# Retention state traffic: four in-place slots for the sample states, and a separate staging buffer for the prompt state

A Trainium2 kernel in raw Bass, reviewed for correctness before it was run.

## The reference

~~~python
import math
import jax
import jax.numpy as jnp
from jax import lax
import numpy as np
D_MODEL = 1024
BATCH = 1
SEQ = 512
DEPTH = 2
DEC_BATCH = 8
DEC_SEQ = 4
PAST_LEN = 1024
PAGE_SIZE = 128
N_RET_LAYERS = DEPTH // 2
N_ATTN_LAYERS = DEPTH - N_RET_LAYERS
RET_HEADS = 4
RET_DK = D_MODEL // RET_HEADS
RET_DV = 2 * D_MODEL // RET_HEADS
RET_CHUNK = 128
N_HEADS = 16
N_KV_HEADS = 4
HEAD_DIM = 64
GROUP = N_HEADS // N_KV_HEADS
WINDOW = 128
D_FF = ((8 * D_MODEL // 3 + 255) // 256) * 256
ROPE_THETA = 10000.0
EPS = 1e-6
NEG_INF = -1e30
kernel_name = "yoco_retention_swa_sink_decoder_step"
def _rms(x, g):
    xf = x.astype(jnp.float32)
    y = xf * lax.rsqrt(jnp.mean(xf * xf, axis=-1, keepdims=True) + EPS)
    return (y * g.astype(jnp.float32)).astype(x.dtype)
def _rope(x, pos):
    d = x.shape[-1]
    half = d // 2
    inv = 1.0 / (ROPE_THETA ** (jnp.arange(half, dtype=jnp.float32) / half))
    ang = pos.astype(jnp.float32)[:, None] * inv[None, :]
    cos = jnp.cos(ang)[None, :, None, :]
    sin = jnp.sin(ang)[None, :, None, :]
    xf = x.astype(jnp.float32)
    x1, x2 = xf[..., :half], xf[..., half:]
    return jnp.concatenate([x1 * cos - x2 * sin, x2 * cos + x1 * sin], axis=-1).astype(x.dtype)
def _ret_log_decay():
    return jnp.log(1.0 - 2.0 ** (-5.0 - jnp.arange(RET_HEADS, dtype=jnp.float32)))
def _retention(q, k, v, s0, chunk):
    B, L, H, DK = q.shape
    DV = v.shape[-1]
    n = L // chunk
    lg = _ret_log_decay()
    idx = jnp.arange(chunk, dtype=jnp.float32)
    rel = idx[:, None] - idx[None, :]
    dmask = jnp.where(rel >= 0, jnp.exp(lg[:, None, None] * jnp.maximum(rel, 0.0)), 0.0)
    q_dec = jnp.exp(lg[:, None] * (idx + 1.0)).T[None, :, :, None]
    k_dec = jnp.exp(lg[:, None] * (chunk - 1.0 - idx)).T[None, :, :, None]
    c_dec = jnp.exp(lg * chunk)[None, :, None, None]
    def to_chunks(t):
        return t.astype(jnp.float32).reshape(B, n, chunk, H, t.shape[-1]).transpose(1, 0, 2, 3, 4)
    def step(s, inp):
        qc, kc, vc = inp
        scores = jnp.einsum('bihd,bjhd->bhij', qc, kc) * dmask[None]
        inner = jnp.einsum('bhij,bjhe->bihe', scores, vc)
        cross = jnp.einsum('bihd,bhde->bihe', qc, s) * q_dec
        s_new = s * c_dec + jnp.einsum('bjhd,bjhe->bhde', kc * k_dec, vc)
        return s_new, inner + cross
    s_fin, out = lax.scan(step, s0.astype(jnp.float32), (to_chunks(q), to_chunks(k), to_chunks(v)))
    out = out.transpose(1, 0, 2, 3, 4).reshape(B, L, H, DV)
    return out, s_fin
def _retention_layer(x, pos, s0, ln, w_in, w_out, chunk):
    B, L, _ = x.shape
    h = _rms(x, ln)
    proj = h @ w_in
    dq = RET_HEADS * RET_DK
    dv = RET_HEADS * RET_DV
    q = proj[..., :dq].reshape(B, L, RET_HEADS, RET_DK)
    k = proj[..., dq:2 * dq].reshape(B, L, RET_HEADS, RET_DK)
    v = proj[..., 2 * dq:2 * dq + dv].reshape(B, L, RET_HEADS, RET_DV)
    gate = proj[..., 2 * dq + dv:]
    q = _rope(q, pos)
    k = _rope(k, pos) * (RET_DK ** -0.5)
    o, s_fin = _retention(q, k, v, s0, chunk)
    mu = jnp.mean(o, axis=-1, keepdims=True)
    var = jnp.mean(jnp.square(o - mu), axis=-1, keepdims=True)
    o = ((o - mu) * lax.rsqrt(var + EPS)).reshape(B, L, dv).astype(x.dtype)
    return (jax.nn.silu(gate) * o) @ w_out, s_fin
def _swiglu(x, ln, w_in, w_out):
    h = _rms(x, ln) @ w_in
    a, b = h[..., :D_FF], h[..., D_FF:]
    return (jax.nn.silu(a) * b) @ w_out
def _shared_kv(x, pos, ln_kv, w_kv, k_norm):
    B, L, _ = x.shape
    kv = _rms(x, ln_kv) @ w_kv
    dk = N_KV_HEADS * HEAD_DIM
    k = kv[..., :dk].reshape(B, L, N_KV_HEADS, HEAD_DIM)
    v = kv[..., dk:].reshape(B, L, N_KV_HEADS, HEAD_DIM)
    k = _rope(_rms(k, k_norm), pos)
    return k, v
def _sink_attend(q, k, v, mask, sink):
    s = jnp.einsum('...qhgd,...khd->...hgqk', q.astype(jnp.float32), k.astype(jnp.float32)) * (HEAD_DIM ** -0.5)
    s = jnp.where(mask, s, NEG_INF)
    sk = sink.astype(jnp.float32)[:, :, None, None]
    m = jnp.maximum(jnp.max(s, axis=-1, keepdims=True), sk)
    p = jnp.exp(s - m)
    denom = jnp.sum(p, axis=-1, keepdims=True) + jnp.exp(sk - m)
    o = jnp.einsum('...hgqk,...khd->...qhgd', p / denom, v.astype(jnp.float32))
    return o.astype(q.dtype)
def _band_blocks(t):
    B, L = t.shape[:2]
    tb = t.reshape(B, L // WINDOW, WINDOW, t.shape[2], t.shape[3])
    prev = jnp.pad(tb, ((0, 0), (1, 0), (0, 0), (0, 0), (0, 0)))[:, :-1]
    return jnp.concatenate([prev, tb], axis=2)
def _window_layer(x, pos, kk, vv, mask, ln, w_q, q_norm, sink, w_o, banded):
    B, L, _ = x.shape
    q = (_rms(x, ln) @ w_q).reshape(B, L, N_HEADS, HEAD_DIM)
    q = _rope(_rms(q, q_norm), pos)
    if banded:
        q = q.reshape(B, L // WINDOW, WINDOW, N_KV_HEADS, GROUP, HEAD_DIM)
    else:
        q = q.reshape(B, L, N_KV_HEADS, GROUP, HEAD_DIM)
    o = _sink_attend(q, kk, vv, mask, sink.reshape(N_KV_HEADS, GROUP))
    return o.reshape(B, L, N_HEADS * HEAD_DIM) @ w_o
def _forward(x, pos, ret_s0, win_k, win_v, ln_ret, w_ret_in, w_ret_out, ln_ffn, w_ffn_in, w_ffn_out,
             ln_kv, w_kv, k_norm, ln_attn, w_q, q_norm, sinks, w_o):
    B, L, _ = x.shape
    banded = win_k is None
    chunk = math.gcd(L, RET_CHUNK)
    ret_states = []
    kk = vv = mask = None
    k_rows = v_rows = None
    for layer in range(DEPTH):
        if layer < N_RET_LAYERS:
            y, s = _retention_layer(x, pos, ret_s0[layer], ln_ret[layer], w_ret_in[layer], w_ret_out[layer], chunk)
            ret_states.append(s)
            x = x + y
        else:
            if layer == N_RET_LAYERS:
                k_new, v_new = _shared_kv(x, pos, ln_kv, w_kv, k_norm)
                if banded:
                    nb = L // WINDOW
                    kk, vv = _band_blocks(k_new), _band_blocks(v_new)
                    qi = jnp.arange(WINDOW)
                    kj = jnp.arange(2 * WINDOW) - WINDOW
                    rel = qi[:, None] - kj[None, :]
                    band = (rel >= 0) & (rel < WINDOW)
                    kabs = jnp.arange(nb)[:, None] * WINDOW + kj[None, :]
                    mask = (band[None] & (kabs >= 0)[:, None, :])[:, None, None]
                    w_keep = min(WINDOW, L)
                    k_rows, v_rows = k_new[:, -w_keep:], v_new[:, -w_keep:]
                else:
                    wc = win_k.shape[1]
                    kk = jnp.concatenate([win_k.astype(k_new.dtype), k_new], axis=1)
                    vv = jnp.concatenate([win_v.astype(v_new.dtype), v_new], axis=1)
                    kpos = jnp.concatenate([PAST_LEN - wc + jnp.arange(wc), pos])
                    rel = pos[:, None] - kpos[None, :]
                    mask = (rel >= 0) & (rel < WINDOW)
                    k_rows, v_rows = kk[:, -wc:], vv[:, -wc:]
            j = layer - N_RET_LAYERS
            x = x + _window_layer(x, pos, kk, vv, mask, ln_attn[j], w_q[j], q_norm[j], sinks[j], w_o[j], banded)
        x = x + _swiglu(x, ln_ffn[layer], w_ffn_in[layer], w_ffn_out[layer])
    return x, jnp.stack(ret_states), k_rows, v_rows
def setup_inputs(seed: int = 0) -> dict:
    key = jax.random.key(seed)
    ks = jax.random.split(key, 20)
    f32 = jnp.float32
    res = (2.0 * DEPTH) ** -0.5
    w_cache = min(WINDOW, PAST_LEN)
    nrm = lambda k, shape, s: jax.random.normal(k, shape, f32) * s
    return {
        "x_prompt": nrm(ks[0], (BATCH, SEQ, D_MODEL), 1.0),
        "x_sample": nrm(ks[1], (DEC_BATCH, DEC_SEQ, D_MODEL), 1.0),
        "state_ret": nrm(ks[2], (N_RET_LAYERS, DEC_BATCH, RET_HEADS, RET_DK, RET_DV), 0.1),
        "cache_k": nrm(ks[3], (DEC_BATCH, w_cache, N_KV_HEADS, HEAD_DIM), 1.0),
        "cache_v": nrm(ks[4], (DEC_BATCH, w_cache, N_KV_HEADS, HEAD_DIM), 1.0),
        "ln_ret": 1.0 + nrm(ks[5], (N_RET_LAYERS, D_MODEL), 0.02),
        "w_ret_in": nrm(ks[6], (N_RET_LAYERS, D_MODEL, 2 * RET_HEADS * RET_DK + 2 * RET_HEADS * RET_DV), D_MODEL ** -0.5),
        "w_ret_out": nrm(ks[7], (N_RET_LAYERS, RET_HEADS * RET_DV, D_MODEL), res * (RET_HEADS * RET_DV) ** -0.5),
        "ln_ffn": 1.0 + nrm(ks[8], (DEPTH, D_MODEL), 0.02),
        "w_ffn_in": nrm(ks[9], (DEPTH, D_MODEL, 2 * D_FF), D_MODEL ** -0.5),
        "w_ffn_out": nrm(ks[10], (DEPTH, D_FF, D_MODEL), res * D_FF ** -0.5),
        "ln_kv": 1.0 + nrm(ks[11], (D_MODEL,), 0.02),
        "w_kv": nrm(ks[12], (D_MODEL, 2 * N_KV_HEADS * HEAD_DIM), D_MODEL ** -0.5),
        "k_norm": 1.0 + nrm(ks[13], (HEAD_DIM,), 0.02),
        "ln_attn": 1.0 + nrm(ks[14], (N_ATTN_LAYERS, D_MODEL), 0.02),
        "w_q": nrm(ks[15], (N_ATTN_LAYERS, D_MODEL, N_HEADS * HEAD_DIM), D_MODEL ** -0.5),
        "q_norm": 1.0 + nrm(ks[16], (N_ATTN_LAYERS, HEAD_DIM), 0.02),
        "sinks": nrm(ks[17], (N_ATTN_LAYERS, N_HEADS), 0.5),
        "w_o": nrm(ks[18], (N_ATTN_LAYERS, N_HEADS * HEAD_DIM, D_MODEL), res * (N_HEADS * HEAD_DIM) ** -0.5),
    }
def reference(x_prompt, x_sample, state_ret, cache_k, cache_v, ln_ret, w_ret_in, w_ret_out, ln_ffn, w_ffn_in,
              w_ffn_out, ln_kv, w_kv, k_norm, ln_attn, w_q, q_norm, sinks, w_o):
    B, L, _ = x_prompt.shape
    T = x_sample.shape[1]
    s0_prompt = jnp.zeros((N_RET_LAYERS, B, RET_HEADS, RET_DK, RET_DV), jnp.float32)
    y_prompt, state_ret_prompt, cache_k_prompt, cache_v_prompt = _forward(
        x_prompt, jnp.arange(L), s0_prompt, None, None, ln_ret, w_ret_in, w_ret_out, ln_ffn, w_ffn_in,
        w_ffn_out, ln_kv, w_kv, k_norm, ln_attn, w_q, q_norm, sinks, w_o)
    y_sample, state_ret_sample, cache_k_sample, cache_v_sample = _forward(
        x_sample, PAST_LEN + jnp.arange(T), state_ret, cache_k, cache_v, ln_ret, w_ret_in, w_ret_out, ln_ffn,
        w_ffn_in, w_ffn_out, ln_kv, w_kv, k_norm, ln_attn, w_q, q_norm, sinks, w_o)
    return (y_prompt, y_sample, state_ret_prompt, state_ret_sample, cache_k_prompt, cache_v_prompt,
            cache_k_sample, cache_v_sample)
_drawn_inputs = setup_inputs
def setup_inputs(seed=0):
    import zlib
    import numpy as np
    out = dict(_drawn_inputs(seed))
    spreads = {}
    factors = {'ln_ffn': 5.123,
     'ln_kv': 7.949,
     'k_norm': 7.92,
     'ln_attn': 31.042,
     'q_norm': 26.661,
     'sinks': 200.0}
    for name, (base, spread) in spreads.items():
        noise = np.random.default_rng([zlib.crc32(name.encode()), seed]).standard_normal(out[name].shape)
        drawn = base * np.exp(spread * noise) if base else spread * noise
        out[name] = jnp.asarray(drawn.astype(out[name].dtype))
    for name, factor in factors.items():
        out[name] = (out[name] * factor).astype(out[name].dtype)
    return out
~~~

## The kernel before

This version passed the check below.

Parts that the change does not touch are left out, as marked.

~~~python
from contextlib import ExitStack
import numpy as np
import concourse.bass as bass
from concourse import mybir
F32 = mybir.dt.float32
F32R = mybir.dt.float32r
ACT = mybir.ActivationFunctionType
ALU = mybir.AluOpType
AX = mybir.AxisListType
P = 128
D = 1024
KT = D // P
B, TD = 8, 4
NS_TOK = B * TD
SEQ = 512
NCH = SEQ // P
T = NS_TOK + SEQ
HT = T // 2
RH, DK, DV = 4, 256, 512
FF = 2816
NH, NKV, HD = 16, 4, 64
GROUP = NH // NKV
PAST, WIN = 1024, 128
BLK = KT * P
ROUNDS = (8, 8, 6)
assert sum(ROUNDS) * P == FF
RET_BLOCKS = 16
RET_FIRST = 4
N_FFN0 = RH * RET_BLOCKS
FFN_BLOCKS = sum(2 * p + KT for p in ROUNDS)
N_ATT = N_FFN0 + FFN_BLOCKS
N_FFN1 = N_ATT + 4 + 8 + 8
NB = N_FFN1 + FFN_BLOCKS
C_IDENT, C_ONES, C_ONES64, C_ROT = 0, 128, 256, 384
C_REP4 = 512
C_KDEC = C_REP4 + P
C_KDECS = C_KDEC + 16
C_G4 = C_KDECS + 4
C_BMASK = C_G4 + 4
C_EPS = C_BMASK + 8
C_SEL = C_EPS + 1
C_TS = C_SEL + 4 * 32
C_MASK = C_TS + 4 * 32
NC_FIX = C_MASK + 256
G_RET, G_FFN0, G_FFN1, G_KV, G_ATT, G_KN, G_QN = 0, 8, 16, 24, 32, 40, 41
G_SINK = 42
G_SINKS = G_SINK + NH
NG = G_SINKS + NKV
A_Q, A_K, A_V = 0, 1088, 2176
A_VC = 0
A_GATE = 0
A_ST, A_KTOK = 4736, 6016
A_O = 4736
A_SS, A_SIN, A_SOUT, A_CROSS = 7040, 7072, 9120, 11168
A_TMP = 11680
A_DEC, A_COS, A_SIN_T = 12768, 13280, 13824
A_SEL, A_GATE_S, A_O_S = 14368, 14400, 14528
ARENA = 15168
A_HID = 0
A_QT, A_KTT, A_VT, A_COSA, A_SINA = 0, 4352, 5440, 6720, 7264
A_KCT, A_VCACHE, A_NRM, A_SMASK = 7808, 9856, 11904, 14080
A_KC = (11904, 12928)
A_S, A_PT = (11904, 12960), 6720
A_PS, A_PPT = (7808, 8832, 11904), (12960, 9856)
QMW = 1056
V_BANKS = (2, 3, 6, 7, 0)
KTR_BANKS, KREP_BANK = (1, 4), 5
S_AT = ((1, 0), (4, 0), (5, 0), (4, 384))
SS_BANK, SS_COL = 5, 256
VREP_BANK, PST_BANK = 1, 6
O_BANKS = (4, 5, 2, 3)
GATE_PAIR, CROSS_BANK, VAR_BANK = 0, 2, 3
UPD_PAIRS = (2, 3)
QK_PAIRS = (2, 1, 0, 2)
SO_BANK, SOT_BANK = 6, 6
OUT_PAIRS = ((1, 3), (0, 2))
class Index:
    def __init__(self, c, *terms):
        self.c, self.terms = c, terms
    def __add__(self, n):
        return Index(self.c + n, *self.terms)
    def loop(self, stride, i):
        return Index(self.c, *self.terms, (stride, i))
    def half(self):
        return Index(self.c // 2, *[(s // 2, i) for s, i in self.terms])
    def times(self, m):
        return Index(self.c * m, *[(s * m, i) for s, i in self.terms])
    @property
    def v(self):
        out = self.c
        for s, i in self.terms:
            out = i * s + out
        return out
class Chain:
# ... lines 95 to 100 left out
        self.eng.wait_ge(self.sem, (self.at + self.k).v)
    def enter(self, i, per):
        self.saved = (self.at, self.k)
        self.at, self.k = (self.at + self.k).loop(per, i), 0
    def leave(self, times, per):
        assert self.k == per, f"a turn has {self.k} steps, not {per}"
        at, k = self.saved
        self.at, self.k = at + (k + per * times), 0
V_RET = 10
BIAS = 4
OUT_BIAS = 2
def build(nc, A):
    with ExitStack() as ctx:
        sb = lambda n, s, d=F32: ctx.enter_context(nc.sbuf_tensor(n, s, d))
        sem = lambda n: ctx.enter_context(nc.semaphore(n))
        x = sb("x", [P, KT, T])
        xg_hi, xg_lo = sb("xg_hi", [P, KT, T], F32R), sb("xg_lo", [P, KT, T], F32R)
        pr_hi, pr_lo = sb("pr_hi", [P, KT, T], F32R), sb("pr_lo", [P, KT, T], F32R)
        w_raw = sb("w_raw", [P, 2, BLK])
# ... lines 120 to 123 left out
        arena = sb("arena", [P, ARENA])
        s_hi, s_lo = sb("s_hi", [P, 2, DV], F32R), sb("s_lo", [P, 2, DV], F32R)
        v_stack = sb("v_stack", [P, DV], F32R)
        k_stack = sb("k_stack", [P, DK], F32R)
        k_masked = pr_hi[:, 4:8, :].rearrange("p k t -> p (k t)")[:, 0:B * DK].rearrange("p (b d) -> p b d", b=B)
        q_masked = pr_lo[:, 4:8, :].rearrange("p k t -> p (k t)")[:, 0:2 * QMW]
        small, pt_new = sb("small", [P, 64]), sb("pt_new", [32, P])
        ps = ctx.enter_context(nc.psum_tensor("ps", [P, 8, 512], F32))
# ... lines 132 to 138 left out
        gp_chain, v_chain, a_chain = sem("gp_chain"), sem("v_chain"), sem("a_chain")
        x_in, x_squared, dec_in = [sem(f"x_in{k}") for k in range(KT // 2)], sem("x_squared"), sem("dec_in")
        v_sum, v_evac, v_centred = sem("v_sum"), sem("v_evac"), sem("v_centred")
        qk_evac, gate_evac, out_evac = sem("qk_evac"), sem("gate_evac"), sem("out_evac")
        krep_done, ktr_done, scores_done = sem("krep_done"), sem("ktr_done"), sem("scores_done")
        ktok_done, masked_done, pstate_mm, pstate_evac = sem("ktok_done"), sem("masked_done"), sem("pstate_mm"), sem("pstate_evac")
        inner_done, o_evac = sem("inner_done"), sem("o_evac")
        khi_done, kmask_done, vrep_mm, vhi_done, vlo_done = sem("khi_done"), sem("kmask_done"), sem("vrep_mm"), sem("vhi_done"), sem("vlo_done")
        qhi_done, qlo_done, qm_zero = sem("qhi_done"), sem("qlo_done"), sem("qm_zero")
        s_in, s_hi_done, s_lo_done = [sem("s_in0"), sem("s_in1")], sem("s_hi_done"), sem("s_lo_done")
        s_out_free = sem("s_out_free")
        state_read, upd_done, s_new, s_out = sem("state_read"), sem("upd_done"), sem("s_new"), [sem("s_out0"), sem("s_out1")]
        cross_evac, so_done, gate_pre, gate_act, gate_kept = sem("cross_evac"), sem("so_done"), sem("gate_pre"), sem("gate_act"), sem("gate_kept")
        so_centred, so_sqrt, so_normed, so_turned = sem("so_centred"), sem("so_sqrt"), sem("so_normed"), sem("so_turned")
        so_mixed, so_hi, so_lo = sem("so_mixed"), sem("so_hi"), sem("so_lo")
        osq_done, osqsum_done = sem("osq_done"), sem("osqsum_done")
        var_mm, var_sqrt, mixed, mixed_hi, mixed_lo = sem("var_mm"), sem("var_sqrt"), sem("mixed"), sem("mixed_hi"), sem("mixed_lo")
        evac = sem("evac")
        ta_done, silu_done, hid_done, hid_hi, hid_lo = sem("ta_done"), sem("silu_done"), sem("hid_done"), sem("hid_hi"), sem("hid_lo")
        nrm_sq, nrm_mm, nrm_sqrt, nrm_y, rot_mm, rope_done = sem("nrm_sq"), sem("nrm_mm"), sem("nrm_sqrt"), sem("nrm_y"), sem("rot_mm"), sem("rope_done")
        q_raw, va_done, kc_in, kct_mm, kct_done, qsr_done = sem("q_raw"), sem("va_done"), sem("kc_in"), sem("kct_mm"), sem("kct_done"), sem("qsr_done")
        att_s, att_max, att_exp, att_p, att_tr, att_pt, att_pv = sem("att_s"), sem("att_max"), sem("att_exp"), sem("att_p"), sem("att_tr"), sem("att_pt"), sem("att_pv")
        cos_done, att_hi, att_lo, att_masked = sem("cos_done"), sem("att_hi"), sem("att_lo"), sem("att_masked")
        kout_mm, kout_done, copies, y_out, caches_out = sem("kout_mm"), sem("kout_done"), sem("copies"), sem("y_out"), sem("caches_out")
        def ar(off, *shape):
            n = int(np.prod(shape))
# ... lines 165 to 174 left out
        g_col = lambda o, k: gain[:, o + k:o + k + 1]
        tok = lambda t: slice(0, P) if t == 0 else slice(NS_TOK + P * (t - 1), NS_TOK + P * t)
        q_t, k_t = ar(A_Q, 2, T), ar(A_K, 2, T)
        v_of = ar(A_V, 5, DV)
        v_tok = lambda t: v_of[:, (t - 1) % 5, :]
        v_cen = ar(A_VC, NCH, DV)
        k_tok = ar(A_KTOK, NCH, DK)
        o_t, gate_t, osq = ar(A_O, 4, SEQ), ar(A_GATE, 4, T), ar(A_V, 4, SEQ)
        ss_t = arena[0:32, A_SS:A_SS + 32]
        s_raw, s_outb = ar(A_SIN, 2, 2 * DV), ar(A_SOUT, 2, 2, DV)
        cross = arena[0:64, A_CROSS:A_CROSS + DV]
        so_tok = arena[0:32, A_CROSS:A_CROSS + DV]
        tmp = ar(A_TMP, 2, T)
        osum = ar(A_TMP, 2, SEQ)
        dec = arena[:, A_DEC:A_DEC + SEQ]
        sel_h = arena[0:64, A_SEL:A_SEL + 32]
        gate_s, o_s = ar(A_GATE_S, 4, NS_TOK), ar(A_O_S, 4, NS_TOK)
        v_sums = small[:, 0:8]
        so_sum, so_var = small[0:32, 8:9], small[0:32, 9:10]
        k_rep = ar(A_TMP, 2, P)
        k_st = arena[:, A_TMP + 256:A_TMP + 512]
        ofs_st = (0, 512, 896, 1152)
        st = lambda J: arena[:, A_ST + ofs_st[J]:A_ST + ofs_st[J] + SEQ - P * J]
        units = [(c, g) for c in range(NCH) for g in range(NKV)]
        block = ctx.enter_context(nc.Block())
        @block.sync
        def _(sp):
            def weights(n):
                if n.terms or n.c >= 2:
                    sp.wait_ge(w_lo_done, (n + (-1)).v)
                src = A["w"][bass.ds(n.v, 1)].rearrange("a p n -> (a p) n") if n.terms else A["w"][n.c]
                sp.dma_start(w_raw[:, n.c % 2, :], src).then_inc(w_in[n.c % 2], 16)
            def state(one, h, b):
                if one.terms or one.c or b >= 2:
                    sp.wait_ge(s_new, (one.times(B) + (b - 1)).v)
                src = A["state"][b][bass.ds(h, 1)].rearrange("a (t p) e -> (a p) t e", p=P)
                sp.dma_start(s_raw[:, b % 2, :].rearrange("p (t e) -> p t e", t=2), src).then_inc(s_in[b % 2], 16)
            def head(one, h, last_head):
                n = one.times(RET_BLOCKS) + RET_FIRST
                for c in range(4):
                    weights(n + (6 + c))
                for g in range(4):
                    if g < 3:
                        for b in (2 * g + 2, 2 * g + 3):
                            state(one, h, b)
                    elif not last_head:
                        for b in range(2):
                            state(one + 1, h + 1, b)
                    weights(n + (10 + g))
                if not last_head:
                    for c in range(8):
                        weights(n + (14 + c))
            for n in range(2):
                weights(Index(n))
            for b in range(2):
                state(Index(0), 0, b)
            for n in range(2, RET_FIRST + 6):
                weights(Index(n))
            with sp.Fori(0, RH - 1) as h:
                head(Index(0).loop(1, h), h, False)
            head(Index(RH - 1), RH - 1, True)
            n0 = N_FFN0 + 2
            with sp.Fori(0, (NB - n0) // 2) as i:
                for c in range(2):
                    weights(Index(n0 + c).loop(2, i))
        def split_hi(act, n):
            act.wait_ge(w_in[n.c % 2], (n.half() + 1).times(16).v)
            act.wait_ge(blocks, (n + 1).v)
            nc.scalar.activation(w_hi[:, n.c % 4, :], w_raw[:, n.c % 2, :], ACT.Copy).then_inc(w_hi_done, 1)
        def split_lo(dve, n):
            dve.wait_ge(w_hi_done, (n + 1).v)
            nc.vector.tensor_tensor(w_lo[:, n.c % 4, :], w_raw[:, n.c % 2, :], w_hi[:, n.c % 4, :].bitcast(F32),
                                    ALU.subtract).then_inc(w_lo_done, 1)
        def product(pe, bank_pair, w_of, n_k, mov, tail=None):
            hi, lo = mov
            for k in range(n_k):
                if tail is not None:
                    tail(k)
                for w, xs in ((0, (hi, lo)), (1, (hi,))):
# ... lines 254 to 277 left out
        def stats_act(act, r, tok_major):
# ... lines 279 to 283 left out
            else:
                act.sem_inc(stat_sqrt, 1)
            nc.scalar.activation(two(rstd[:, :]), pair(3), ACT.Sqrt, bias=eps, scale=1.0 / D).then_inc(stat_sqrt, 1)
        def stats_dve(dve, r, tok_major):
# ... lines 288 to 290 left out
            else:
                dve.sem_inc(rstd_done, 1)
            nc.vector.reciprocal(rstd[:, :], rstd[:, :]).then_inc(rstd_done, 1)
            dve.wait_ge(rstd_done, 2 * r + 2)
        @block.gpsimd
        def _(gp):
            gp.dma_start(cst[:, :], A["cst"]).then_inc(cst_in, 16)
            gp.dma_start(arena[:, A_COS:A_COS + 2 * T], A["rope_ret"]).then_inc(table_in, 16)
            gp.dma_start(dec, A["dec"][0]).then_inc(dec_in, 16)
            nc.gpsimd.memset(q_masked.bitcast(F32), 0.0).then_inc(qm_zero, 1)
            for name, out in (("cache_k", "ck_s"), ("cache_v", "cv_s")):
                gp.dma_start(A[out][:, 0:WIN - TD, :], A[name][:, TD:WIN, :]).then_inc(copies, 16)
            count = [0]
            def sumsq(r, k, ready, val):
                gp.wait_ge(ready, val)
                if k == 0:
                    if r:
                        gp.wait_ge(stat_mm, r)
                    last = nc.gpsimd.tensor_tensor(sqsum[:, :], x[:, k, :], x[:, k, :], ALU.mult)
                else:
                    nc.gpsimd.tensor_tensor(sq[:, :], x[:, k, :], x[:, k, :], ALU.mult).then_inc(gp_chain, 1)
# ... lines 312 to 315 left out
                    last.then_inc(sumsq_done, 1)
                else:
                    last.then_inc(gp_chain, 1)
                    count[0] += 1
                    gp.wait_ge(gp_chain, count[0])
            for h in range(RH):
                if h + 1 < RH:
                    gp.wait_ge(masked_done, h + 1)
                    gp.dma_start(dec, A["dec"][h + 1]).then_inc(dec_in, 16)
                if h:
                    gp.wait_ge(s_out[0], 16 * 5 * h)
                    gp.wait_ge(s_out[1], 16 * 4 * h)
                gp.sem_inc(s_out_free, 1)
                gp.wait_ge(pstate_evac, h + 1)
                gp.dma_start(A["st_p"][0, h].rearrange("(t p) e -> p t e", p=P), s_outb[:, 0, :, :]).then_inc(s_out[0], 16)
                for b in range(B):
                    j = B * h + b
                    gp.wait_ge(s_new, j + 1)
                    gp.dma_start(A["st_s"][b, h].rearrange("(t p) e -> p t e", p=P), s_outb[:, (b + 1) % 2, :, :])\
                        .then_inc(s_out[(b + 1) % 2], 16)
            for k in range(KT):
                sumsq(1, k, out_evac, 4 * (RH - 1) + OUT_BIAS + k // 2 + 1)
            gp.wait_ge(so_lo, RH)
            for s in range(2):
                gp.wait_ge(s_out[s], 16 * RH * (5 - s))
            gp.dma_start(arena[:, A_COSA:A_COSA + 2 * T], A["rope_att"]).then_inc(table_in, 16)
            gp.dma_start(arena[:, A_SMASK:A_SMASK + 1056], A["smask"]).then_inc(table_in, 16)
            gp.dma_start(ar(A_VCACHE, B, 256), A["cache_v"].rearrange("b w f -> w b f")).then_inc(kc_in, 16)
            for half in range(2):
                gp.dma_start(ar(A_KC[half], 4, 256), A["cache_k"][4 * half:4 * half + 4].rearrange("b w f -> w b f")).then_inc(kc_in, 16)
            for k in range(KT):
                sumsq(2, k, x_done, k + 1)
            kt, qt = ar(A_KTT, 2, T), ar(A_QT, KT, T)
            for i in range(10):
# ... lines 350 to 355 left out
            for b in range(B):
                gp.dma_start(A["cv_s"][b, WIN - TD:WIN, :], v_att[TD * b:TD * b + TD, 0, :]).then_inc(caches_out, 16)
            gp.wait_ge(kout_done, 2)
            k_out = sqsum[:, 0:512].rearrange("p (a b) -> p a b", a=2)
            gp.dma_start(A["ck_p"], k_out[:, 0, :]).then_inc(caches_out, 16)
            for b in range(B):
                gp.dma_start(A["ck_s"][b, WIN - TD:WIN, :], k_out[TD * b:TD * b + TD, 1, :]).then_inc(caches_out, 16)
            gp.wait_ge(caches_out, 16 * (2 + 2 * B))
            for k in range(KT):
                sumsq(3, k, x_done, KT + k + 1)
            for k in range(KT):
                gp.wait_ge(x_done, 2 * KT + k + 1)
                gp.dma_start(A["y"][:, k, :], x[:, k, :]).then_inc(y_out, 16)
            gp.wait_ge(y_out, 16 * KT)
            gp.wait_ge(copies, 32)
            for s in range(2):
                gp.wait_ge(s_out[s], 16 * RH * (5 - s))
        @block.scalar
        def _(act):
            ch = Chain(act, a_chain)
            def gained_hi(k, off, dst, done):
                nc.scalar.activation(dst[:, k, :], x[:, k, :], ACT.Copy, scale=g_col(off, k)).then_inc(done, 1)
            for k in range(0, KT, 2):
                act.dma_start(x[:, k:k + 2, :], A["x"][:, k:k + 2, :]).then_inc(x_in[k // 2], 16)
                if k == 0:
                    act.dma_start(gain[:, :], A["gain"]).then_inc(gain_in, 16)
# ... lines 382 to 391 left out
            def qk(h, n, tail):
# ... lines 393 to 397 left out
                for d in range(2):
                    qv = q_masked[:, d * QMW:(d + 1) * QMW].rearrange("p (b c) -> p b c", c=132)
                    last = nc.scalar.activation(qv[:, :, 0:TD], q_t[:, d, 0:NS_TOK].rearrange("p (b t) -> p b t", t=TD), ACT.Copy)
                last.then_inc(qhi_done, 1)
                for d in range(2):
                    last = nc.scalar.activation(k_rep[:, d, :].rearrange("p (r t) -> p r t", r=4),
                                                k_t[:, d, 0:NS_TOK].unsqueeze(1).broadcast_to([P, 4, NS_TOK]), ACT.Copy)
                last.then_inc(krep_done, 1)
            def head(one, last_head):
                n, s_at = one.times(RET_BLOCKS) + RET_FIRST, one.times(B)
                split_hi(act, n + 4)
                act.wait_ge(khi_done, (one.times(2) + 1).v)
                nc.scalar.activation(k_stack[:, :], k_st, ACT.Copy).then_inc(khi_done, 1)
                split_hi(act, n + 5)
                split_hi(act, n + 6)
                for t in range(5):
                    if t < 4:
                        act.wait_ge(v_sum, (one.times(4) + (t + 1)).v)
                    else:
                        act.wait_ge(blocks, (n + (4 + BIAS)).v)
                    nc.scalar.activation(v_tok(t), ps[:, V_BANKS[t], :], ACT.Copy, scale=rstd_tok[:, t:t + 1],
                                         accum_out=v_sums[:, t:t + 1]).then_inc(v_evac, 1)
                act.wait_ge(vrep_mm, (one + 1).v)
                nc.scalar.activation(v_stack[:, :], ps[:, VREP_BANK, :], ACT.Copy).then_inc(vhi_done, 1)
                split_hi(act, n + 7)
                def state_hi(b):
                    act.wait_ge(s_in[b % 2], ((s_at + b).half() + 1).times(16).v)
                    act.wait_ge(state_read, (s_at + (b + 1)).v)
                    nc.scalar.activation(s_hi[:, :, :], s_raw[:, b % 2, :].rearrange("p (t e) -> p t e", t=2), ACT.Copy)\
                        .then_inc(s_hi_done, 1)
                state_hi(0)
                act.wait_ge(pstate_mm, (one + 1).v)
                act.wait_ge(s_out_free, (one + 1).v)
                nc.scalar.activation(s_outb[:, 0, :, :], ps[:, PST_BANK:PST_BANK + 2, :], ACT.Copy).then_inc(pstate_evac, 1)
                act.wait_ge(inner_done, (one + 1).v)
                for e in (2, 0):
                    last = nc.scalar.activation(o_t[:, e:e + 2, :], ps[:, O_BANKS[e]:O_BANKS[e] + 2, :], ACT.Copy)
                ch.link(last)
                act.sem_inc(o_evac, 1)
                nc.scalar.activation(osq, o_t, ACT.Square).then_inc(osq_done, 1)
                for g in range(4):
                    state_hi(2 * g + 1)
                    if g < 3:
# ... lines 441 to 445 left out
                    if g == 0:
                        act.wait_ge(var_mm, (one + 1).v)
                        nc.scalar.activation(osum[:, 0, :], ps[:, VAR_BANK, :], ACT.Sqrt, bias=eps, scale=1.0 / DV).then_inc(var_sqrt, 1)
                act.wait_ge(gate_act, (one.times(4) + 4).v)
                nc.scalar.activation(gate_s, gate_t[:, :, 0:NS_TOK], ACT.Copy).then_inc(gate_kept, 1)
                act.wait_ge(upd_done, (s_at + B).v)
                nc.scalar.activation(cross, ps[0:64, CROSS_BANK, :], ACT.Copy).then_inc(cross_evac, 1)
                split_hi(act, n + 11)
                def tail(c):
                    if c == 0:
                        act.wait_ge(mixed, (one + 1).v)
                        nc.scalar.activation(pr_hi[:, 0:4, NS_TOK:T], o_t, ACT.Copy).then_inc(mixed_hi, 1)
                    if c == 1:
                        act.wait_ge(so_centred, (one + 1).v)
                        ch.link(nc.scalar.activation(ps[0:32, SO_BANK, :], so_tok, ACT.Square, accum_out=so_var))
                        nc.scalar.activation(so_var, so_var, ACT.Sqrt, bias=eps[0:32, :], scale=1.0 / DV).then_inc(so_sqrt, 1)
                    if c == 2:
                        act.wait_ge(so_mixed, (one + 1).v)
                        nc.scalar.activation(pr_hi[:, 0:4, 0:NS_TOK], o_s, ACT.Copy).then_inc(so_hi, 1)
                if last_head:
                    for c in range(3):
                        tail(c)
# ... lines 468 to 478 left out
            qk(Index(0), Index(0), lambda c: None)
            with act.Fori(0, RH - 1) as h:
                ch.enter(h, 2)
                head(Index(0).loop(1, h), False)
                ch.leave(RH - 1, 2)
            head(Index(RH - 1), True)
            def ffn(n0, r_stats, layer):
                out_hi = pr_hi if layer == 0 else xg_hi
                pairs = sum(ROUNDS) * layer
                for r, np_ in enumerate(ROUNDS):
                    def turn(n, q, m):
                        for p2 in range(2):
# ... lines 491 to 498 left out
                            nc.scalar.activation(out_hi[:, bass.ds((m + p2).v, 1), :].rearrange("p a t -> p (a t)"),
                                                 hid[:, 2 * p2 + 1, :], ACT.Copy).then_inc(hid_hi, 1)
                    n = Index(n0)
                    first = 1 if r == 0 else 0
# ... lines 503 to 526 left out
            for half in range(2):
                act.wait_ge(kct_mm, half + 1)
                nc.scalar.activation(kct[:, :, half * 512:half * 512 + 512], ps[:, 4:6, :], ACT.Copy).then_inc(kct_done, 1)
            stats_act(act, 2, True)
            for c in range(2, 4):
# ... lines 532 to 555 left out
            act.wait_ge(kout_mm, 1)
            nc.scalar.activation(k_out[:, 0, :], ps[:, 3, 0:256], ACT.Copy).then_inc(kout_done, 1)
            nc.scalar.activation(k_out[0:32, 1, :], ps[0:32, 4, 0:256], ACT.Copy).then_inc(kout_done, 1)
            qs_keep = sq[:, 0:256].rearrange("p (u c) -> p u c", u=2)
            act.wait_ge(sumsq_done, 3)
# ... lines 561 to 564 left out
            def exps_s(g):
                S = ar(A_S[g % 2], 1056)
# ... lines 567 to 572 left out
            for g in range(NKV):
# ... lines 574 to 577 left out
                nc.scalar.activation(ar(A_PT, B, P), ps[:, 3:5, :].rearrange("p b (c q) -> p (b c) q", q=P), ACT.Copy)
                nc.scalar.activation(pt_new[:, :], ps[0:32, 5, 0:P], ACT.Copy).then_inc(att_pt, 1)
                if g + 2 < NKV:
                    exps_s(g + 2)
                act.wait_ge(att_pv, g + 1)
                nc.scalar.activation(xg_hi[lo_p:lo_p + 64, 4 * u:4 * u + 4, 0:NS_TOK],
                                     ps[lo_p:lo_p + 64, 6 + g % 2, 0:P].rearrange("p (j t) -> p j t", j=4), ACT.Copy).then_inc(att_hi, 1)
            def exps(n):
                c, g = units[n]
                w0 = P if c == 0 else 0
                e = 4 * (n % 4)
                S = ar(A_PS[n % 3], 4, 256)
# ... lines 590 to 597 left out
            def probs_t(n):
                k0 = 1 if units[n][0] == 0 else 0
                act.wait_ge(att_tr, NKV + n + 1)
                if n >= 2:
                    act.wait_ge(att_pv, NKV + n - 1)
                nc.scalar.activation(ar(A_PPT[n % 2], 2, 512)[:, k0:2, :], ps[:, 4 + k0:6, :], ACT.Copy).then_inc(att_pt, 1)
            def outs(n):
                c, g = units[n]
                u, lo_p = g // 2, 64 * (g % 2)
                act.wait_ge(att_pv, NKV + n + 1)
                nc.scalar.activation(xg_hi[lo_p:lo_p + 64, 4 * u:4 * u + 4, tok(c + 1)],
                                     ps[lo_p:lo_p + 64, 6 + n % 2, :].rearrange("p (j t) -> p j t", j=4), ACT.Copy).then_inc(att_hi, 1)
            for n in range(-3, len(units)):
                if 0 <= n + 1 < len(units):
# ... lines 612 to 622 left out
        def _(pe):
# ... lines 624 to 626 left out
            def qk(h, n, before, beside):
                for c in range(4):
# ... lines 629 to 632 left out
                    product(pe, QK_PAIRS[c], w_tile(Index(c)), KT, xg, lambda k: beside(c, k)).then_inc(blocks, 1)
            def head(one, last_head):
                n, s_at = one.times(RET_BLOCKS) + RET_FIRST, one.times(B)
                pe.wait_ge(qk_evac, (one.times(2) + 1).v)
# ... lines 637 to 676 left out
                last.then_inc(inner_done, 1)
                def state(b):
                    pe.wait_ge(s_lo_done, (s_at + b + 1).v)
                    if b == 0:
                        pe.wait_ge(o_evac, (one + 1).v)
                        pe.wait_ge(qlo_done, (one + 1).v)
                        pe.wait_ge(kmask_done, (one + 1).v)
                    for d in range(2):
                        for i, s_part in enumerate((s_hi, s_lo)):
                            last = pe.matmul(ps[:, CROSS_BANK, :], q_masked[:, d * QMW + b * P:d * QMW + b * P + P], s_part[:, d, :],
                                             start=(b == 0 and d == 0 and i == 0), stop=(b == B - 1 and d == 1 and i == 1))
                    last.then_inc(state_read, 1)
                    if b == 1:
                        pe.wait_ge(pstate_evac, (one + 1).v)
                    if b >= 2:
                        pe.wait_ge(s_new, (s_at + (b - 1)).v)
                    for d in range(2):
                        last = pe.matmul(ps[:, 2 * UPD_PAIRS[b % 2] + d, :], k_masked[:, b, d * P:d * P + P], v_stack[:, :], start=True, stop=True)
                    last.then_inc(upd_done, 1)
                pe.wait_ge(vlo_done, (one + 1).v)
                for g in range(4):
# ... lines 698 to 700 left out
                    product(pe, GATE_PAIR, w_tile(Index(g)), KT, xg,
                            lambda k: state(2 * g) if k == KT // 2 else None).then_inc(blocks, 1)
                    state(2 * g + 1)
                    if g == 0:
                        pe.wait_ge(osqsum_done, (one + 1).v)
                        pe.matmul(ps[:, VAR_BANK, :], ones, osum[:, 1, :], start=True, stop=True).then_inc(var_mm, 1)
                def before(c):
                    if c == 0:
                        pe.wait_ge(s_new, (s_at + (B - 1)).v)
                    if c == 1:
                        pe.wait_ge(cross_evac, (one + 1).v)
# ... lines 712 to 714 left out
                def beside(c, k):
                    if (c, k) == (1, 1):
                        pe.wait_ge(s_new, (s_at + B).v)
                        pe.wait_ge(cross_evac, (one + 1).v)
                    if (c, k) == (1, 2):
# ... lines 720 to 761 left out
            def ffn(n0, r_stats, layer):
                mov, hid = (xg, pr) if layer == 0 else (pr, xg)
                pairs = sum(ROUNDS) * layer
                for r, np_ in enumerate(ROUNDS):
# ... lines 766 to 787 left out
                    n0 += KT
            pe.wait_ge(out_evac, 4 * RH - 1 + OUT_BIAS)
            ffn(N_FFN0, 1, 0)
            for c in range(2):
# ... lines 792 to 864 left out
            for g in range(NKV):
# ... lines 866 to 871 left out
                S = ar(A_S[g % 2], 1056)
# ... lines 873 to 893 left out
            def turned(n):
                k0 = 1 if units[n][0] == 0 else 0
                S = ar(A_PS[n % 3], 4, 256)
# ... lines 897 to 924 left out
        def _(dve):
            V = nc.vector
# ... lines 927 to 945 left out
            def qk(h, n, tail):
# ... lines 947 to 966 left out
                for d in range(2):
                    qv = q_masked[:, d * QMW:(d + 1) * QMW].rearrange("p (b c) -> p b c", c=132)
                    last = tt(qv[:, :, NS_TOK:NS_TOK + TD], q_t[:, d, 0:NS_TOK].rearrange("p (b t) -> p b t", t=TD),
                              qv[:, :, 0:TD].bitcast(F32), ALU.subtract)
                last.then_inc(qlo_done, 1)
            def head(one, h, last_head):
                n, s_at = one.times(RET_BLOCKS) + RET_FIRST, one.times(B)
                hc = lambda off: cst[:, bass.ds(h + off, 1)]
                V.tensor_copy(sel_h, cst[0:64, bass.ds(h * 32 + C_SEL, 32)])
# ... lines 976 to 994 left out
                dve.wait_ge(v_evac, (one.times(5) + 5).v)
                ch.link(V.tensor_scalar(v_sums[:, 0:5], v_sums[:, 0:5], -1.0 / DV, None, ALU.mult))
                for J in range(NCH):
                    last = V.tensor_scalar(v_cen[:, J, :], v_tok(J + 1), v_sums[:, J + 1:J + 2], None, ALU.add)
                last.then_inc(v_centred, 1)
                dve.wait_ge(vhi_done, (one + 1).v)
                for r in (32, 96):
                    last = tt(v_stack[r:r + 32, :], ps[r:r + 32, VREP_BANK, :], v_stack[r:r + 32, :].bitcast(F32), ALU.subtract)
                last.then_inc(vlo_done, 1)
                split_lo(dve, n + 7)
                def state_lo(b):
                    dve.wait_ge(s_hi_done, (s_at + b + 1).v)
                    tt(s_lo[:, :, :], s_raw[:, b % 2, :].rearrange("p (t e) -> p t e", t=2), s_hi[:, :, :].bitcast(F32),
                       ALU.subtract).then_inc(s_lo_done, 1)
                def new_state(b):
                    dve.wait_ge(upd_done, (s_at + b + 1).v)
                    if b == 0:
                        dve.wait_ge(s_out_free, (one + 1).v)
                    elif b % 2:
                        dve.wait_ge(s_out[0], (one.times(5) + (1 + b // 2)).times(16).v)
                    else:
                        dve.wait_ge(s_out[1], (one.times(4) + b // 2).times(16).v)
                    up = 2 * UPD_PAIRS[b % 2]
                    V.scalar_tensor_tensor(out=s_outb[:, (b + 1) % 2, :, :], in0=s_raw[:, b % 2, :].rearrange("p (t e) -> p t e", t=2),
                                           scalar=hc(C_G4), in1=ps[:, up:up + 2, :], op0=ALU.mult, op1=ALU.add).then_inc(s_new, 1)
                state_lo(0)
                for g in range(4):
                    state_lo(2 * g + 1)
                    new_state(2 * g)
                    if g == 0:
                        dve.wait_ge(osq_done, (one + 1).v)
                        ch.link(tt(osum, osq[:, 0:2, :], osq[:, 2:4, :], ALU.add))
                        tt(osum[:, 1, :], osum[:, 0, :], osum[:, 1, :], ALU.add).then_inc(osqsum_done, 1)
                    if g == 1:
                        dve.wait_ge(var_sqrt, (one + 1).v)
                        ch.link(V.reciprocal(osum[:, 0, :], osum[:, 0, :]))
                    if g == 2:
                        ch.link(tt(o_t, o_t, osum[:, 0, :].unsqueeze(1).broadcast_to([P, 4, SEQ]), ALU.mult))
                    dve.wait_ge(blocks, (n + (4 + g + 1 + BIAS)).v)
                    tt(two(gate_t[:, g, :]), pair(GATE_PAIR), two(rstd[:, :]), ALU.mult).then_inc(gate_pre, 1)
                    if g < 3:
# ... lines 1036 to 1039 left out
                def tail(c):
# ... lines 1041 to 1044 left out
                    if c == 1:
# ... lines 1046 to 1049 left out
                        ch.link(V.tensor_reduce(so_sum, ps[0:32, SO_BANK, :], AX.X, ALU.add))
                        ch.link(V.tensor_scalar(so_sum, so_sum, -1.0 / DV, None, ALU.mult))
                        V.tensor_scalar(so_tok, ps[0:32, SO_BANK, :], so_sum, None, ALU.add).then_inc(so_centred, 1)
                    if c == 2:
# ... lines 1054 to 1056 left out
                    if c == 3:
# ... lines 1058 to 1060 left out
                        tt(pr_lo[:, 0:4, 0:NS_TOK], o_s, pr_hi[:, 0:4, 0:NS_TOK].bitcast(F32), ALU.subtract).then_inc(so_lo, 1)
                n_out = n + (8 if last_head else 12)
                if last_head:
                    for c in range(4):
                        tail(c)
                else:
                    qk(one + 1, n + 8, tail)
                for g in range(4):
                    dve.wait_ge(blocks, (n_out + (g + 1 + BIAS)).v)
                    for m in range(2):
                        xm = two(x[:, 2 * g + m, :])
                        last = tt(xm, xm, pair(OUT_PAIRS[(g + last_head) % 2][m]), ALU.add)
                    last.then_inc(out_evac, 1)
                    if not last_head or g < 2:
                        split_lo(dve, n_out + (4 + g))
                    if last_head:
                        for k in (2 * g, 2 * g + 1):
                            gained_lo(k, G_FFN0, xg_hi, xg_lo, xg_hi_done, KT + k + 1, xg_lo_done)
# ... lines 1079 to 1215 left out
            def maxima(n):
# ... lines 1217 to 1223 left out
                src = ps[:, 2 * (n % 2):2 * (n % 2) + 2, :].rearrange("p b (j c) -> p (b j) c", j=2)[:, :, w0:256]
                V.scalar_tensor_tensor(out=S[:, :, w0:256], in0=src, scalar=HD ** -0.5, in1=mask, op0=ALU.mult, op1=ALU.add).then_inc(att_masked, 1)
                dve.wait_ge(att_masked, NKV + n + 1)
                ch.link(V.tensor_reduce(mx, S[:, :, w0:256], AX.X, ALU.max))
# ... lines 1228 to 1256 left out
def _tables():
    f = np.float32
    lg = np.log((1.0 - 2.0 ** (-5.0 - np.arange(RH, dtype=f))).astype(f)).astype(f)
    pos = np.concatenate([np.tile(PAST + np.arange(TD), B), np.arange(SEQ)]).astype(f)
    def rope(half):
        inv = (f(1.0) / (f(10000.0) ** (np.arange(half, dtype=f) / f(half)))).astype(f)
        ang = (pos[None, :] * inv[np.arange(P) % half][:, None]).astype(f)
# ... lines 1264 to 1335 left out
def kernel(**inputs):
# ... lines 1337 to 1351 left out
    arrays["gain"] = np.ascontiguousarray(np.concatenate([
        tiles(inp["ln_ret"][0]), tiles(inp["ln_ffn"][0]), tiles(inp["ln_ffn"][1]), tiles(inp["ln_kv"]), tiles(inp["ln_attn"][0]),
        np.tile(inp["k_norm"], 2)[:, None], np.tile(inp["q_norm"][0], 2)[:, None],
# ... lines 1355 to 1360 left out
    aps = {k: nc.dram_tensor(f"in_{k}", a.shape, F32, kind="ExternalInput").ap() for k, a in arrays.items()}
    aps |= {k: nc.dram_tensor(f"out_{k}", s, F32, kind="ExternalOutput").ap() for k, s in outs.items()}
# ... lines 1363 to 1372 left out
~~~

## The change

The sample retention states used two input buffers and two output buffers, and the prompt state shared one of the output buffers. The change merges these into four slots, `s_buf`. Each state is loaded, split, updated in place and stored from its own slot, so loads can run up to four states ahead. The prompt state is staged in the temporary area `A_TMP` under its own semaphore `pst_out`, which removes the `s_out_free` handshake. The bulk cache copies on the gpsimd queue move behind the first head's state stores so that they no longer compete with the start-up loads.

~~~diff
--- before.py
+++ after.py
@@ -50,9 +50,9 @@
 A_VC = 0
 A_GATE = 0
 A_ST, A_KTOK = 4736, 6016
 A_O = 4736
-A_SS, A_SIN, A_SOUT, A_CROSS = 7040, 7072, 9120, 11168
+A_SS, A_STATES, A_CROSS = 7040, 7072, 11168
 A_TMP = 11680
 A_DEC, A_COS, A_SIN_T = 12768, 13280, 13824
 A_SEL, A_GATE_S, A_O_S = 14368, 14400, 14528
 ARENA = 15168
@@ -106,8 +106,9 @@
         assert self.k == per, f"a turn has {self.k} steps, not {per}"
         at, k = self.saved
         self.at, self.k = at + (k + per * times), 0
 V_RET = 10
+S_SLOTS = 4
 BIAS = 4
 OUT_BIAS = 2
 def build(nc, A):
     with ExitStack() as ctx:
@@ -144,11 +145,11 @@
         ktok_done, masked_done, pstate_mm, pstate_evac = sem("ktok_done"), sem("masked_done"), sem("pstate_mm"), sem("pstate_evac")
         inner_done, o_evac = sem("inner_done"), sem("o_evac")
         khi_done, kmask_done, vrep_mm, vhi_done, vlo_done = sem("khi_done"), sem("kmask_done"), sem("vrep_mm"), sem("vhi_done"), sem("vlo_done")
         qhi_done, qlo_done, qm_zero = sem("qhi_done"), sem("qlo_done"), sem("qm_zero")
-        s_in, s_hi_done, s_lo_done = [sem("s_in0"), sem("s_in1")], sem("s_hi_done"), sem("s_lo_done")
-        s_out_free = sem("s_out_free")
-        state_read, upd_done, s_new, s_out = sem("state_read"), sem("upd_done"), sem("s_new"), [sem("s_out0"), sem("s_out1")]
+        s_in, s_hi_done, s_lo_done = [sem(f"s_in{s}") for s in range(S_SLOTS)], sem("s_hi_done"), sem("s_lo_done")
+        pst_out = sem("pst_out")
+        state_read, upd_done, s_new, s_out = sem("state_read"), sem("upd_done"), sem("s_new"), [sem(f"s_out{s}") for s in range(S_SLOTS)]
         cross_evac, so_done, gate_pre, gate_act, gate_kept = sem("cross_evac"), sem("so_done"), sem("gate_pre"), sem("gate_act"), sem("gate_kept")
         so_centred, so_sqrt, so_normed, so_turned = sem("so_centred"), sem("so_sqrt"), sem("so_normed"), sem("so_turned")
         so_mixed, so_hi, so_lo = sem("so_mixed"), sem("so_hi"), sem("so_lo")
         osq_done, osqsum_done = sem("osq_done"), sem("osqsum_done")
@@ -180,9 +181,10 @@
         v_cen = ar(A_VC, NCH, DV)
         k_tok = ar(A_KTOK, NCH, DK)
         o_t, gate_t, osq = ar(A_O, 4, SEQ), ar(A_GATE, 4, T), ar(A_V, 4, SEQ)
         ss_t = arena[0:32, A_SS:A_SS + 32]
-        s_raw, s_outb = ar(A_SIN, 2, 2 * DV), ar(A_SOUT, 2, 2, DV)
+        s_buf = ar(A_STATES, S_SLOTS, 2, DV)
+        pst = ar(A_TMP, 2, DV)
         cross = arena[0:64, A_CROSS:A_CROSS + DV]
         so_tok = arena[0:32, A_CROSS:A_CROSS + DV]
         tmp = ar(A_TMP, 2, T)
         osum = ar(A_TMP, 2, SEQ)
@@ -204,32 +206,33 @@
                     sp.wait_ge(w_lo_done, (n + (-1)).v)
                 src = A["w"][bass.ds(n.v, 1)].rearrange("a p n -> (a p) n") if n.terms else A["w"][n.c]
                 sp.dma_start(w_raw[:, n.c % 2, :], src).then_inc(w_in[n.c % 2], 16)
             def state(one, h, b):
-                if one.terms or one.c or b >= 2:
-                    sp.wait_ge(s_new, (one.times(B) + (b - 1)).v)
+                if one.terms or one.c or b >= S_SLOTS:
+                    sp.wait_ge(s_out[b % S_SLOTS], (one.times(B // S_SLOTS) + b // S_SLOTS).times(16).v)
                 src = A["state"][b][bass.ds(h, 1)].rearrange("a (t p) e -> (a p) t e", p=P)
-                sp.dma_start(s_raw[:, b % 2, :].rearrange("p (t e) -> p t e", t=2), src).then_inc(s_in[b % 2], 16)
+                sp.dma_start(s_buf[:, b % S_SLOTS, :, :], src).then_inc(s_in[b % S_SLOTS], 16)
             def head(one, h, last_head):
                 n = one.times(RET_BLOCKS) + RET_FIRST
                 for c in range(4):
                     weights(n + (6 + c))
                 for g in range(4):
-                    if g < 3:
-                        for b in (2 * g + 2, 2 * g + 3):
+                    for s in range(2):
+                        b = 2 * g + s + S_SLOTS
+                        if b < B:
                             state(one, h, b)
-                    elif not last_head:
-                        for b in range(2):
-                            state(one + 1, h + 1, b)
-                    weights(n + (10 + g))
+                        elif not last_head:
+                            state(one + 1, h + 1, b - B)
+                        if s == 0:
+                            weights(n + (10 + g))
                 if not last_head:
                     for c in range(8):
                         weights(n + (14 + c))
             for n in range(2):
                 weights(Index(n))
-            for b in range(2):
-                state(Index(0), 0, b)
             for n in range(2, RET_FIRST + 6):
+                if n - 4 in range(S_SLOTS):
+                    state(Index(0), 0, n - 4)
                 weights(Index(n))
             with sp.Fori(0, RH - 1) as h:
                 head(Index(0).loop(1, h), h, False)
             head(Index(RH - 1), RH - 1, True)
@@ -297,10 +300,8 @@
             gp.dma_start(cst[:, :], A["cst"]).then_inc(cst_in, 16)
             gp.dma_start(arena[:, A_COS:A_COS + 2 * T], A["rope_ret"]).then_inc(table_in, 16)
             gp.dma_start(dec, A["dec"][0]).then_inc(dec_in, 16)
             nc.gpsimd.memset(q_masked.bitcast(F32), 0.0).then_inc(qm_zero, 1)
-            for name, out in (("cache_k", "ck_s"), ("cache_v", "cv_s")):
-                gp.dma_start(A[out][:, 0:WIN - TD, :], A[name][:, TD:WIN, :]).then_inc(copies, 16)
             count = [0]
             def sumsq(r, k, ready, val):
                 gp.wait_ge(ready, val)
                 if k == 0:
@@ -321,24 +322,23 @@
             for h in range(RH):
                 if h + 1 < RH:
                     gp.wait_ge(masked_done, h + 1)
                     gp.dma_start(dec, A["dec"][h + 1]).then_inc(dec_in, 16)
-                if h:
-                    gp.wait_ge(s_out[0], 16 * 5 * h)
-                    gp.wait_ge(s_out[1], 16 * 4 * h)
-                gp.sem_inc(s_out_free, 1)
                 gp.wait_ge(pstate_evac, h + 1)
-                gp.dma_start(A["st_p"][0, h].rearrange("(t p) e -> p t e", p=P), s_outb[:, 0, :, :]).then_inc(s_out[0], 16)
+                gp.dma_start(A["st_p"][0, h].rearrange("(t p) e -> p t e", p=P), pst).then_inc(pst_out, 16)
                 for b in range(B):
-                    j = B * h + b
-                    gp.wait_ge(s_new, j + 1)
-                    gp.dma_start(A["st_s"][b, h].rearrange("(t p) e -> p t e", p=P), s_outb[:, (b + 1) % 2, :, :])\
-                        .then_inc(s_out[(b + 1) % 2], 16)
+                    gp.wait_ge(s_new, B * h + b + 1)
+                    gp.dma_start(A["st_s"][b, h].rearrange("(t p) e -> p t e", p=P), s_buf[:, b % S_SLOTS, :, :])\
+                        .then_inc(s_out[b % S_SLOTS], 16)
+                if h == 0:
+                    for name, out in (("cache_k", "ck_s"), ("cache_v", "cv_s")):
+                        gp.dma_start(A[out][:, 0:WIN - TD, :], A[name][:, TD:WIN, :]).then_inc(copies, 16)
             for k in range(KT):
                 sumsq(1, k, out_evac, 4 * (RH - 1) + OUT_BIAS + k // 2 + 1)
             gp.wait_ge(so_lo, RH)
-            for s in range(2):
-                gp.wait_ge(s_out[s], 16 * RH * (5 - s))
+            gp.wait_ge(pst_out, 16 * RH)
+            for s in range(S_SLOTS):
+                gp.wait_ge(s_out[s], 16 * RH * B // S_SLOTS)
             gp.dma_start(arena[:, A_COSA:A_COSA + 2 * T], A["rope_att"]).then_inc(table_in, 16)
             gp.dma_start(arena[:, A_SMASK:A_SMASK + 1056], A["smask"]).then_inc(table_in, 16)
             gp.dma_start(ar(A_VCACHE, B, 256), A["cache_v"].rearrange("b w f -> w b f")).then_inc(kc_in, 16)
             for half in range(2):
@@ -367,10 +367,11 @@
                 gp.wait_ge(x_done, 2 * KT + k + 1)
                 gp.dma_start(A["y"][:, k, :], x[:, k, :]).then_inc(y_out, 16)
             gp.wait_ge(y_out, 16 * KT)
             gp.wait_ge(copies, 32)
-            for s in range(2):
-                gp.wait_ge(s_out[s], 16 * RH * (5 - s))
+            gp.wait_ge(pst_out, 16 * RH)
+            for s in range(S_SLOTS):
+                gp.wait_ge(s_out[s], 16 * RH * B // S_SLOTS)
         @block.scalar
         def _(act):
             ch = Chain(act, a_chain)
             def gained_hi(k, off, dst, done):
@@ -420,16 +421,15 @@
                 act.wait_ge(vrep_mm, (one + 1).v)
                 nc.scalar.activation(v_stack[:, :], ps[:, VREP_BANK, :], ACT.Copy).then_inc(vhi_done, 1)
                 split_hi(act, n + 7)
                 def state_hi(b):
-                    act.wait_ge(s_in[b % 2], ((s_at + b).half() + 1).times(16).v)
+                    act.wait_ge(s_in[b % S_SLOTS], (one.times(B // S_SLOTS) + (b // S_SLOTS + 1)).times(16).v)
                     act.wait_ge(state_read, (s_at + (b + 1)).v)
-                    nc.scalar.activation(s_hi[:, :, :], s_raw[:, b % 2, :].rearrange("p (t e) -> p t e", t=2), ACT.Copy)\
+                    nc.scalar.activation(s_hi[:, :, :], s_buf[:, b % S_SLOTS, :, :], ACT.Copy)\
                         .then_inc(s_hi_done, 1)
                 state_hi(0)
                 act.wait_ge(pstate_mm, (one + 1).v)
-                act.wait_ge(s_out_free, (one + 1).v)
-                nc.scalar.activation(s_outb[:, 0, :, :], ps[:, PST_BANK:PST_BANK + 2, :], ACT.Copy).then_inc(pstate_evac, 1)
+                nc.scalar.activation(pst, ps[:, PST_BANK:PST_BANK + 2, :], ACT.Copy).then_inc(pstate_evac, 1)
                 act.wait_ge(inner_done, (one + 1).v)
                 for e in (2, 0):
                     last = nc.scalar.activation(o_t[:, e:e + 2, :], ps[:, O_BANKS[e]:O_BANKS[e] + 2, :], ACT.Copy)
                 ch.link(last)
@@ -1003,27 +1003,22 @@
                 last.then_inc(vlo_done, 1)
                 split_lo(dve, n + 7)
                 def state_lo(b):
                     dve.wait_ge(s_hi_done, (s_at + b + 1).v)
-                    tt(s_lo[:, :, :], s_raw[:, b % 2, :].rearrange("p (t e) -> p t e", t=2), s_hi[:, :, :].bitcast(F32),
+                    tt(s_lo[:, :, :], s_buf[:, b % S_SLOTS, :, :], s_hi[:, :, :].bitcast(F32),
                        ALU.subtract).then_inc(s_lo_done, 1)
                 def new_state(b):
                     dve.wait_ge(upd_done, (s_at + b + 1).v)
-                    if b == 0:
-                        dve.wait_ge(s_out_free, (one + 1).v)
-                    elif b % 2:
-                        dve.wait_ge(s_out[0], (one.times(5) + (1 + b // 2)).times(16).v)
-                    else:
-                        dve.wait_ge(s_out[1], (one.times(4) + b // 2).times(16).v)
                     up = 2 * UPD_PAIRS[b % 2]
-                    V.scalar_tensor_tensor(out=s_outb[:, (b + 1) % 2, :, :], in0=s_raw[:, b % 2, :].rearrange("p (t e) -> p t e", t=2),
+                    V.scalar_tensor_tensor(out=s_buf[:, b % S_SLOTS, :, :], in0=s_buf[:, b % S_SLOTS, :, :],
                                            scalar=hc(C_G4), in1=ps[:, up:up + 2, :], op0=ALU.mult, op1=ALU.add).then_inc(s_new, 1)
                 state_lo(0)
                 for g in range(4):
                     state_lo(2 * g + 1)
                     new_state(2 * g)
                     if g == 0:
                         dve.wait_ge(osq_done, (one + 1).v)
+                        dve.wait_ge(pst_out, (one + 1).times(16).v)
                         ch.link(tt(osum, osq[:, 0:2, :], osq[:, 2:4, :], ALU.add))
                         tt(osum[:, 1, :], osum[:, 0, :], osum[:, 1, :], ALU.add).then_inc(osqsum_done, 1)
                     if g == 1:
                         dve.wait_ge(var_sqrt, (one + 1).v)
~~~

## The check

The check is the build for the chip, then a run in the instruction-level simulator with its race detector on. The run must end, and the outputs must be finite and agree with the reference within bounds. The ways it can end:

A. it passes
B. a data race: two accesses to the same memory (SBUF, PSUM or DRAM) that nothing orders, a PSUM bank conflict among them
C. a semaphore race: a wait that different increments can meet, or an increment or clear that is not ordered with a wait and can change what the wait sees
D. deadlock or hang: instructions wait on each other for ever, whether the build finds the cycle, the simulator stops, or the run times out
E. NaN or inf turns up in an output or on the way
F. wrong values: finite, but they differ from the reference by more than the check allows
G. a read of memory that was never written or still holds another tile's data, or an access out of bounds
H. the build refuses the kernel: no space, an operand or instruction that the hardware rules do not allow, or a check of the builder such as low-precision accumulation
I. the chip stops the program with an error

## The review, before the run

**Space.** `s_buf` takes 4·2·512 = 4096 columns from 7072, so it ends at 11168, which is `A_CROSS`. `pst` covers 11680 to 12704, inside `A_TMP` and below `A_DEC` = 12768. Slot, source and destination shapes are all [128, 2, 512]. Four semaphores are added net, leaving the visible and likely hidden total below the 256 on the core, of which some are reserved.

**Life of a slot.**
- The SP load increments `s_in[b % 4]`, and `state_hi` waits for it.
- `state_lo` waits on `s_hi_done`. PE waits on `s_lo_done` before `upd_done`, and `new_state` waits on `upd_done`. Both reads of the raw state are therefore finished before the in-place write.
- The write uses identical element addresses for `in0` and `out`, so it is safe.
- The gpsimd store waits on `s_new` at `B * h + b + 1`. The next load waits on `s_out[b % S_SLOTS]`.

**Counts.** Each slot sees two loads and two stores per head.
- For b = 4..7 the load wait is 16·(2·one + 1), the store of b−4 in the same head.
- For b = 0..3 of the next head it is 16·2·(one + 1), the store of b+4 in the previous head.
- `state_hi` waits 16·(2·one + b//4 + 1). Head 1, b = 0 gives 48, the third load of slot 0.
- The closing waits are 16·4·8//4 = 128 per slot and 64 for `pst_out`. Both match.
- Only one DMA per slot semaphore is in flight at a time, so no partial increments mix.

**Deadlock.** In the SP queue, state 4 needs only store 0. `weights(n + 10)` needs `w_lo_done` at n+9. State 5 needs store 1, and so on up to next-head state 3, which needs store 7.
- The old queue held `weights(n + 10)` for two new states and `weights(n + 13)` for all eight. In terms of DVE progress, the new queue asks for less.
- A store needs only its `s_new`, and gpsimd no longer waits on earlier stores inside the loop.
- DVE's new wait on `pst_out` at g = 0 depends on `pstate_evac`. ACT issues that before the `o_t` evacuation and needs nothing from `osum`.
- The `dec` reload for head h+1 still follows `masked_done`, as before.

**`pst` in `A_TMP`.** This area is shared with `tmp`, `k_rep`, `k_st` and `osum`.
- *Later writers:* `osum` follows `dve.wait_ge(pst_out, (one + 1).times(16).v)`. ACT's square root follows `var_mm`, which follows `osqsum_done`. The next head's `tmp` comes later on DVE.
- *Previous store:* it is ordered before the next ACT write through `pst_out`, `osqsum_done`, `var_mm` and ACT.
- *`k_rep`:* PE reads it before it issues `pstate_mm`.
- *`k_st`:* ACT reads it for `k_stack` earlier in its own stream. DVE presumably reads it again for the low part, in lines not shown. After its read for `k_stack`, ACT waits for no direct DVE handshake before writing `pst`.

Two indirect chains close the `k_st` case. `VREP_BANK` is bank 1, which also holds scores, so `vrep_mm` must follow DVE's masking. Also, `weights(n + 7)` waits for `w_lo_done` at n+6, so ACT's `split_hi(act, n + 7)` follows DVE's `split_lo` of n+5. A low-part subtraction before either point is ordered ahead of `pst`. ACT puts `k_stack` between n+4 and n+5, and the DVE order very likely mirrors that. This ordering deserves the least trust.

**PSUM.** Banks 6 and 7 are still released by `pstate_evac` before the b = 1 update. The pairs still alternate under the `s_new` wait on PE.

**Arena reuse after retention.** gpsimd waits for `so_lo`, `pst_out` and all four `s_out` before it loads attention tables over this space.

**Cache copies.** They write rows 0..WIN−TD, disjoint from the later row writes, and are still awaited at 32.

**Numerics and chains.** The arithmetic is unchanged, and no `ch.link` was added or removed, so the per-turn chain counts still hold.

Chances: A 82%, B 10%, C 1%, D 3%, E 0.5%, F 1.5%, G 1%, H 0.5%, I 0.5%.

Forecast: A.

## The result

The version passed the check.

## Why

**Nothing in the evidence separates one safeguard from another.** There is one run of the changed version, and it passed. Every slip described below is reasoning from the code and was not run.

**Slot reuse.** A state is now stored from the slot it was loaded into, so the next load must wait for the store rather than for the arithmetic. The change has `sp.wait_ge(s_out[b % S_SLOTS], (one.times(B // S_SLOTS) + b // S_SLOTS).times(16).v)`.
- For b = 4 in head 0 the value is 16, which is the store of b = 0.
- For b = 0 in head 1 it is 32, which is the store of b = 4.
- Keeping the old wait on `s_new` would let the load overwrite a slot that the store is still reading, a data race (not run).
- One more 16 would make load 4 wait for store 4, which needs load 4 first, a deadlock (not run).

**One transfer per slot semaphore.** Store b+4 needs `s_new` for b+4, hence load b+4, hence the finished store b. Load b+4 in turn follows ACT's wait for load b, through `s_hi_done`, `s_lo_done`, `upd_done`, `s_new` and the store. Partial increments of two transfers therefore cannot mix on `s_in` or `s_out`.

**The in-place write.** ACT's read of the slot ends at `s_hi_done` and DVE's read at `s_lo_done`. PE waits for `s_lo_done` before the update that raises `upd_done`, and `new_state` waits for that. `in0` and `out` are the same slice.

**`pst` and `osum`.** Both are `ar(A_TMP, …)` with 1024 columns, so they coincide exactly.
- The line `dve.wait_ge(pst_out, (one + 1).times(16).v)` holds back the first `osum` write until the prompt state has been stored.
- Without it, DVE could write under the store, a data race (not run).
- The same wait protects the next head. ACT waits for `var_mm`, which follows `osqsum_done` and so follows this wait, before it can reach the next `pst` write.

**Order in the SP queue.** SP issues `weights(n + (6 + c))` for four values of c, then state 4. On DVE, `split_lo(dve, n + 7)` comes before `state_lo(0)` and `new_state(0)`. Block n+7 is therefore queued ahead of the wait on store 0. Had state 4 been placed before those four loads, SP would wait for store 0, and DVE could not get past `split_lo(dve, n + 7)`, whose load is queued behind that wait (not run).

**Footprint.** `s_buf` fills 7072 to 11168, exactly the span of the two old buffer pairs. The later attention loads are held by waits for 64 on `pst_out` and 128 on each `s_out`. These are four stores of the prompt state and eight stores per slot.

**What stays unsettled.** `k_st` lies inside `pst`. Any lines where DVE reads it again for the low part of `k_stack` are left out, so a read that must precede ACT's `pst` write cannot be placed. The same goes for PE's reads of `k_rep` and for the earlier uses of `tmp`, which share those columns. The passing run reported no race there. The printed code does not show which of the available chains gives the order.

## On a chip

No chip run is shown, so any gain from the deeper prefetch and the delayed cache copies is open. The in-place update looks safe on the chip too: the Trainium skill's page "VectorE: DVE Perf Modes" ties wrong results from partly overlapping operands to the two-port modes and rules those modes out for a PSUM operand, and here `in1` is in PSUM and the two slices coincide exactly. That argument rests on the page and the code, not on a measurement of this instruction.

## The review in hindsight

The forecast was right. Two steps decided it. The slot counts were worked out with numbers ("Head 1, b = 0 gives 48"). The new user of `A_TMP` was matched against the other users of that area (for `tmp`, only the next head's use), which led to the `pst_out` wait on DVE and to the longer route that protects the next head.

It also named the `k_st` overlap as the place of least trust, which is one place where the printed code runs out; the line on `k_rep` also rests on lines left out. Its two chains there depend on lines left out, and "very likely mirrors that" says so.

Two steps were thinner than they read. "Only one DMA per slot semaphore is in flight at a time" was stated without the chain from store to load that makes it true. The deadlock paragraph compared the old and new queues but did not point out that blocks n+6 to n+9 stand ahead of state 4, although DVE must pass `split_lo(dve, n + 7)` before the first new state. Both conclusions hold.

## What to carry to other kernels

When separate input and output buffers become one in-place slot and the load and the store are on different queues, as here, the next load must wait for the store's completion, here by its semaphore, and the count should be worked out for the first reuse and for the first trip of the next loop. Check also that a semaphore never has two transfers in flight where a wait asks for less than all of them: the Trainium skill's page "DMA: Bandwidth & Descriptors" reports stale data when two transfers in flight shared one. When a buffer moves into a shared scratch area, list every other view of those columns and find what orders each one.
